# Hybrid layer: stick-breaking attention, gated linear recurrence, cross-attention, output projection

A Trainium2 kernel in raw Bass, and a series of changes to it. Each change is traced through the code, then its result is given.

The kernel walks the sequence in tiles of 128 rows with a software pipeline: `steps` calls `body(n, p)` on every engine, and `stages(n)` selects the work for tiles n + 1, n, n - 1 and n - 2. Before and during the first static steps the weights arrive as eight chunks through three `stage` buffers; the pool and vector engines find a scaling factor for each, and the scalar and vector engines write high and low parts for the products. The tensor engine projects, transposes and mixes through eight PSUM banks named `PROJ`, `SCORE`, `TURN`, `SMALL` and `HEADS`, while the scalar and vector engines evacuate them. Order across engines comes only from semaphores: `have(eng, signal, tile)` waits for a per-tile count and skips static negative tiles, and one-off signals such as `w_factor`, `w_hi`, `w_lo` and `m_done` order the start-up. A last loop, `rest`, runs under a flag and adds keys from farther tiles through the tensors kept in DRAM.

## The inputs

The reference program's inputs, by name, type and shape:

~~~text
x: float32 [1, 4096, 1024]
mem: float32 [1, 256, 1024]
norm_g: float32 [1, 1024]
w_in: float32 [1, 1024, 3072]
sb_q_g: float32 [1, 64]
sb_k_g: float32 [1, 64]
conv_w: float32 [1, 4, 256]
conv_b: float32 [1, 256]
w_rg: float32 [1, 4, 64, 64]
b_rg: float32 [1, 256]
w_ig: float32 [1, 4, 64, 64]
b_ig: float32 [1, 256]
lru_lambda: float32 [1, 256]
xa_q_g: float32 [1, 64]
xa_k_g: float32 [1, 64]
mem_g: float32 [1, 1024]
w_mem_kv: float32 [1, 1024, 512]
w_out: float32 [1, 1024, 1024]
~~~

## The kernel

This version passes the check below. Parts that the changes do not touch are left out, as marked.

~~~python
from contextlib import ExitStack
import numpy as np
import concourse.bass as bass
from concourse import mybir
F32 = mybir.dt.float32
F16 = mybir.dt.float16
BF16 = mybir.dt.bfloat16
I32 = mybir.dt.int32
U32 = mybir.dt.uint32
ALU = mybir.AluOpType
ACT = mybir.ActivationFunctionType
AX = mybir.AxisListType
RMAX = bass.bass_isa.ReduceOp.max
P = 128
EPS = 1e-6
TOP = 2.0 ** 14
XTOP = 2.0 ** 10
WTOP = 2.0 ** 14
VDOWN = 2.0 ** -20
EXPONENT = 0x7F800000
LRU_C = 8.0
def hybrid_layer(nc, x, mem, norm_g, w_in, sb_q_g, sb_k_g, conv_w, conv_b, w_rg, b_rg, w_ig, b_ig,
                 lru_lambda, xa_q_g, xa_k_g, mem_g, w_mem_kv, w_out, out):
    S, D = x.shape[1], x.shape[2]
    NT = S // P
    KD = D // P
    GC = 512
    HD = sb_q_g.shape[1]
    HS = D // 2 // HD
    HX = D // 4 // HD
    NM = mem.shape[1]
    MT = NM // P
    LW = conv_w.shape[2]
    LH = LW // P
    TAPS = conv_w.shape[1]
    ZSCALE = HD ** -0.5
    HW = 2 * P
    SEG = HW + 1
    HB = HS // 2
    G_Q, G_K, G_V, G_SG, G_LRU, G_XA = range(6)
    ORDER = [G_Q, G_K, G_XA, G_LRU, G_SG, G_V]
    OC = D // GC
# ... lines 43 to 48 left out
    q_kept = nc.dram_tensor("q_kept", (NT, P, HS // 2, P), F32, kind="Internal").ap()
    k_kept = nc.dram_tensor("k_kept", (NT, P, HS // 2, P), F32, kind="Internal").ap()
    v_kept = nc.dram_tensor("v_kept", (NT, P, 2, GC), F16, kind="Internal").ap()
    gate_kept = nc.dram_tensor("gate_kept", (NT, P, GC), F32, kind="Internal").ap()
    carry_kept = nc.dram_tensor("carry_kept", (NT, P, HS), F32, kind="Internal").ap()
    ctx = ExitStack()
    with ctx:
        def sb(name, shape, dt=F32):
            return ctx.enter_context(nc.sbuf_tensor(name, shape, dt))
        def sem(name):
            return ctx.enter_context(nc.semaphore(name))
# ... lines 60 to 147 left out
        bank = [ctx.enter_context(nc.psum_tensor(f"bank{i}", [P, GC], F32)) for i in range(8)]
        PROJ = bank[0:2]
        SCORE = bank[2:4]
        TURN = bank[4:6]
        SMALL = bank[6]
        HEADS = bank[7]
# ... lines 154 to 201 left out
        def have(eng, signal, tile, each=1, short=0, ahead_of_loop=False):
            if not isinstance(tile, int) or tile >= 0:
                eng.wait_ge(signal, each * (tile + 1) - short)
                if ahead_of_loop or (not isinstance(tile, int) and eng.engine.name in alone):
                    eng.sem_inc(passed, 1)
        def have_dma(eng, signal, tile):
            have(eng, signal, tile, 16)
        def stages(n):
            if not isinstance(n, int):
                return True, True, True, True
            return tuple(0 <= n + d < NT for d in (1, 0, -1, -2))
        def steps(eng, body):
            for n in (-1, 0, 1):
                body(n, n % 2)
            with eng.Fori(1, NT // 2 - 1) as pair:
                body(2 * pair, 0)
                body(2 * pair + 1, 1)
            for n in range(NT - 2, NT + 2):
                body(n, n % 2)
# ... lines 221 to 230 left out
        def rest(eng, row):
            eng.wait_ge(go_on_set, 1)
            flag = eng.value_load(go_on[0:1, 0:1])
            with eng.If(flag > 0):
                with eng.Fori(0, NT // 2 - 1) as r:
                    row(r + 2, 2 * r, (NT - 1) * r, r + 1)
                    row(NT - 1 - r, 2 * r + 1, (NT - 1) * r + r + 1, NT - 2 - r)
            eng.end_ifs()
        CH = 6 + OC
        STAGE = [0, 1, 2, 0, 1, 2, 1, 2]
# ... lines 241 to 243 left out
        def _(sp):
            def load_chunk(c):
                st = STAGE[c]
                before = [b for b in range(c) if STAGE[b] == st]
                if before:
                    sp.wait_ge(w_lo, before[-1] + 1)
                src = w_in_g[ORDER[c]] if c < 6 else w_out_g[c - 6]
                sp.dma_start(stage[st], src).then_inc(stage_loaded[st], 16)
            sp.dma_start(xy[:, :], x_t[0]).then_inc(x_loaded, 16)
            sp.dma_start(g_in[:, :], norm_g[0].rearrange("(k p) -> p k", p=P), allow_slow_non_contiguous=True
                         ).then_inc(gain_loaded, 16)
            load_chunk(0)
            load_chunk(1)
            load_chunk(2)
            sp.dma_start(mem_raw, mem_v).then_inc(mem_loaded, 16)
            sp.dma_start(mem_gain, mem_g[0:1, :].to_broadcast([P, D])).then_inc(mem_loaded, 16)
            sp.dma_start(kv_raw, w_kv_v).then_inc(kv_loaded, 16)
            loads = [(cb[:, :], conv_b[0].rearrange("(h p) -> p h", p=P)),
# ... lines 262 to 266 left out
            for dst, src in ((gq, sb_q_g), (gk, sb_k_g), (gxq, xa_q_g), (gxk, xa_k_g)):
                for i in range(2):
                    loads.append((dst[i * HD:(i + 1) * HD, :], src[0].rearrange("(d o) -> d o", o=1)))
            for dst, src in loads:
                sp.dma_start(dst, src, allow_slow_non_contiguous=True).then_inc(const_loaded, 16)
            sp.wait_ge(zeroed, 1)
            for dst, src in ((rg_blocks, w_rg), (ig_blocks, w_ig)):
                for b in range(LW // HD):
                    r = (b % 2) * HD
                    sp.dma_start(dst[r:r + HD, b // 2, r:r + HD], src[0, b]).then_inc(const_loaded, 16)
            n_const = 16 * (len(loads) + 2 * (LW // HD))
            consts[0] = n_const
            def keep(name, dst, src, tile, ready):
                for signal in ready:
                    have(sp, signal, tile)
                sp.dma_start(dst[tile], src).then_inc(kept[name], 16)
            def body(n, p):
                X, A, B, C = stages(n)
                q = 1 - p
                if C:
                    sp.dma_start(x_res[:, :], x_t[n - 2]).then_inc(res_loaded, 16)
                if B:
                    have_dma(sp, kept["q"], n - 2)
                    have_dma(sp, kept["k"], n - 2)
                    keep("q", q_kept, q_t[:, :, :], n - 1, [s["q_evac"]])
                    keep("k", k_kept, k_t[:, q, :, :], n - 1, [s["k_evac"]])
                    have_dma(sp, kept["carry"], n - 2)
                    keep("carry", carry_kept, carry[:, q, :], n - 1, [s["w1"]])
                if X and not (isinstance(n, int) and n < 0):
                    have(sp, s["turned_y"], n - 2)
                    have(sp, s["turned_x"], n)
                    sp.dma_start(xy[:, :], x_t[n + 1]).then_inc(x_loaded, 16)
                if isinstance(n, int) and n == 0:
                    for c in range(3, CH):
                        load_chunk(c)
                if A:
                    have_dma(sp, kept["gate"], n - 1)
                    have_dma(sp, kept["v"], n - 1)
                    keep("gate", gate_kept, gate[:, p, 0:GC], n, [s["gate_sb"]])
                    keep("v", v_kept, v_sb[:, p, :, :], n, [s["v_read"]])
                if C:
                    have(sp, s["out_ready"], n - 2)
                    sp.dma_start(out_t[n - 2], x_res[:, :]).then_inc(stored, 16)
                    have_dma(sp, stored, n - 2)
            steps(sp, body)
            def row(i, w, before, n_steps):
                for dst, src in ((q_t[:, :, :], q_kept[i]), (gate[:, 0, 0:GC], gate_kept[i]),
                                 (carry[:, 0, :], carry_kept[i]), (x_res[:, :], out_t[i])):
                    sp.dma_start(dst, src).then_inc(far_loaded, 16)
                with sp.Fori(0, n_steps) as j:
                    key = nc.s_assert_within(i - 2 - j, 0, NT - 3)
                    sp.dma_start(k_t[:, 0, :, :], k_kept[key]).then_inc(far_kv, 16)
                    sp.dma_start(v_sb[:, 0, :, :], v_kept[key]).then_inc(far_kv, 16)
                    have(sp, far["summed"], before + j)
                have(sp, far_row["result"], w)
                sp.dma_start(out_t[i], x_res[:, :]).then_inc(far_stored, 16)
                have(sp, far_stored, w, 16)
            rest(sp, row)
        @block.gpsimd
        def _(pool):
            pool.memset(ident[:, :], 0.0).then_inc(ident_zero, 1)
            pool.memset(rg_blocks[:, :, :], 0.0)
            pool.memset(ig_blocks[:, :, :], 0.0).then_inc(zeroed, 1)
            pool.memset(mhalf_c[:, :], -0.5)
            pool.memset(restart[:, :], 0.0)
            pool.memset(k_t[:, 1, :, :], 0.0)
            pool.memset(v_sb[:, 1, :, :], 0.0)
            pool.memset(h_sb[:, :, :], 0.0)
            pool.memset(conv_in[:, :, :], 0.0).then_inc(zeroed, 1)
            pool.wait_ge(zeroed, 2)
            pool.memset(restart[:, :].rearrange("p (h s) -> p h s", s=SEG)[:, :, HW:SEG], 1.0)
            pool.affine_select(out=ident[:, :], in_=ident[:, :], compare_op=ALU.not_equal, fill=1.0, base=0,
                               pattern=[[-1, P]], channel_multiplier=1).then_inc(const_made, 1)
            def chunk_max(c):
                pool.wait_ge(w_top, c + 1)
                if c:
                    pool.wait_ge(w_factor, c)
                pool.partition_all_reduce(w_max_all[:, :], w_max[:, :], P, RMAX).then_inc(w_top_all, 1)
            def memory_rows():
                pool.wait_ge(m_sq, MT)
                pool.tensor_scalar(rs_m[:, 0:MT], ss_m[:, 0:MT], 1.0 / D, EPS, ALU.mult, ALU.add).then_inc(m_mid, 1)
                pool.wait_ge(m_mid, 1)
                pool.tensor_tensor(rs_m[:, 0:MT], rs_m[:, 0:MT], mhalf_c[:, :].to_broadcast([P, MT]), ALU.pow
                                   ).then_inc(m_rs, 1)
            def memory_heads():
                pool.wait_ge(m_kv_sum, MT)
                pool.tensor_scalar(rs_m[:, :], ss_m[:, :], 1.0 / HD, EPS, ALU.mult, ALU.add).then_inc(m_mid, 1)
                pool.wait_ge(m_mid, 2)
                pool.tensor_tensor(rs_m[:, :], rs_m[:, :], mhalf_c[:, :].to_broadcast([P, MT * HX]), ALU.pow
                                   ).then_inc(m_rs, 1)
            def body(n, p):
                X, A, B, C = stages(n)
                first = isinstance(n, int) and n == 0
                if first:
                    chunk_max(0)
                    memory_rows()
                    for c in range(1, 5):
                        chunk_max(c)
                    memory_heads()
                    chunk_max(5)
                if B:
                    for half in range(2):
                        have(pool, s[f"sig{half}"], n - 1)
                        hs = slice(half * HB, half * HB + HB)
                        pool.affine_select(out=fail[:, hs, P:HW], in_=fail[:, hs, P:HW], compare_op=ALU.is_gt, fill=1.0,
                                           base=0, pattern=[[0, HB], [-1, P]], channel_multiplier=1)
                        pool.affine_select(out=take[:, hs, P:HW], in_=take[:, hs, P:HW], compare_op=ALU.is_gt, fill=0.0,
                                           base=0, pattern=[[0, HB], [-1, P]], channel_multiplier=1
                                           ).then_inc(s[f"masked{half}"], 1)
                if A:
                    have(pool, s["xq_sum"], n)
                    have(pool, s["normed"], n - 1)
                    pool.tensor_scalar(rs[:, :], ss[:, :], 1.0 / HD, EPS, ALU.mult, ALU.add).then_inc(s["rs_mid"], 1)
                    have(pool, s["rs_mid"], n)
                    pool.tensor_tensor(rs[:, :], rs[:, :], mhalf_c[:, :].to_broadcast([P, 20]), ALU.pow
                                       ).then_inc(s["rs_done"], 1)
                if first:
                    chunk_max(6)
                    chunk_max(7)
                if B:
                    have(pool, s["gates_read"], n - 1)
                    have(pool, s["conv"], n - 1, TAPS)
                    pool.tensor_tensor(in_g[:, :, :], in_g[:, :, :], xc[:, :, :], ALU.mult).then_inc(s["ui_done"], 1)
                    have(pool, s["beta_done"], n - 1)
                    have(pool, s["ui_done"], n - 1)
                    pool.tensor_tensor(in_g[:, :, :], in_g[:, :, :], beta[:, :, :], ALU.mult).then_inc(s["u_done"], 1)
                if X:
                    have(pool, s["x_sq"], n + 1)
                    have(pool, s["x_scaled"], n)
                    pool.tensor_scalar(rs_x[:, :], ss_x[:, :], 1.0 / D / XTOP ** 2, EPS / XTOP ** 2, ALU.mult, ALU.add
                                       ).then_inc(s["x_rs_mid"], 1)
                    have(pool, s["x_rs_mid"], n + 1)
                    pool.tensor_tensor(rs_x[:, :], rs_x[:, :], mhalf_c[:, :], ALU.pow).then_inc(s["x_rs"], 1)
                if first:
                    pool.wait_ge(w_lo, CH)
                    pool.memset(fail[:, :, HW:SEG], 1.0).then_inc(fail_ones, 1)
            steps(pool, body)
            pool.wait_ge(left_top, 1)
            pool.partition_all_reduce(left_all[:, :], left_max[:, :], P, RMAX).then_inc(left_top_all, 1)
        @block.scalar
        def _(act):
            def memory_rows():
                act.wait_ge(mem_loaded, 32)
                for m in range(MT):
                    act.activation(mem_t[:, 0:D // NM, :].rearrange("p k m -> p (k m)"), mem_raw[:, m, :], ACT.Square,
                                   accum_out=ss_m[:, m:m + 1]).then_inc(m_sq, 1)
                    act.wait_ge(m_sq, m + 1)
            def lru_exp():
                act.wait_ge(lam_abs, 1)
                act.activation(tiny[:, 1, :], tiny[:, 0, :], ACT.Exp, scale=-1.0).then_inc(lam_exp, 1)
            def memory_values(m):
                at = slice(m * HX * HD, (m + 1) * HX * HD)
                act.wait_ge(m_kv, m + 1)
                act.activation(mv_sb[:, m, :], SCORE[m][:, HX * HD:2 * HX * HD], ACT.Copy)
                act.activation(mk_raw[:, at], SCORE[m][:, 0:HX * HD], ACT.Copy)
                act.activation(mk_squares[:, at], SCORE[m][:, 0:HX * HD], ACT.Square).then_inc(m_kv_sq, 1)
            def chunk_high(c):
                act.wait_ge(w_factor, c + 1)
                if c < 6:
                    g = ORDER[c]
                    if g in (G_SG, G_V):
                        act.wait_ge(m_kv, MT)
                    for k in range(KD):
                        last = act.activation(w_pair[:, g, 0, k, :], stage[STAGE[c]][:, k, :], ACT.Copy,
                                              scale=g_scaled[:, c % 2, k:k + 1])
                else:
                    act.wait_ge(w_lo, 4 if c == 6 else c)
                    last = act.activation(wo_pair[:, c - 6, 0], stage[STAGE[c]], ACT.Copy, scale=g_scaled[:, c % 2, 0:1])
                last.then_inc(w_hi, 1)
            def turned_high(signal):
                for b in range(2):
                    last = act.activation(turned[:, 0, 4 * b:4 * b + 4, :], TURN[b][:, :].rearrange("p (c t) -> p c t", t=P),
                                          ACT.Copy, scale=WTOP)
                last.then_inc(signal, 1)
            def body(n, p):
                X, A, B, C = stages(n)
                q = 1 - p
                first = isinstance(n, int) and n == 0
                if first:
                    chunk_high(0)
                    memory_rows()
                    chunk_high(1)
                if B:
                    have(act, s["turned_qk"], n - 1)
                    have_dma(act, kept["k"], n - 2)
                    act.activation(k_t[:, q, :, :], TURN[1][:, :].rearrange("p (c t) -> p c t", t=P), ACT.Copy,
                                   scale=gk[:, :]).then_inc(s["k_evac"], 1)
                if A:
                    have(act, proj_done[0], n)
# ... lines 456 to 458 left out
                    act.activation(squares, PROJ[0][:, :], ACT.Square, scale=unscale[:, G_Q:G_Q + 1]
                                   ).then_inc(s["q_read"], 1)
                if first:
                    chunk_high(2)
                def sigmoids(half):
                    have(act, s[f"scores{half}"], n - 1)
                    for odd in range(2):
                        hs = slice(half * HB + odd, half * HB + HB, 2)
                        z = SCORE[odd][:, :].rearrange("p (h s) -> p h s", s=HW)
                        act.activation(fail[:, hs, 0:HW], z, ACT.Sigmoid, scale=-ZSCALE)
                        last = act.activation(take[:, hs, :], z, ACT.Sigmoid, scale=ZSCALE)
                    last.then_inc(s[f"sig{half}"], 1)
                if B:
                    if isinstance(n, int) and n == 1:
                        act.wait_ge(fail_ones, 1)
                    sigmoids(0)
                if A:
                    have(act, proj_done[1], n)
                    have(act, s["q_sum"], n)
                    act.activation(k_raw[:, :, :], PROJ[1][:, :].rearrange("p (h d) -> p h d", d=HD), ACT.Copy,
                                   scale=unscale[:, G_K:G_K + 1])
                    act.activation(squares, PROJ[1][:, :], ACT.Square, scale=unscale[:, G_K:G_K + 1]
                                   ).then_inc(s["k_read"], 1)
                if first:
                    chunk_high(3)
                    for m in range(MT):
                        memory_values(m)
                    lru_exp()
                    chunk_high(4)
                if B:
                    sigmoids(1)
                if A:
                    have(act, proj_done[2], n)
                    have(act, s["k_sum"], n)
                    have(act, s["y_mixed"], n - 2)
                    u = unscale[:, G_XA:G_XA + 1]
                    act.activation(xq_raw[:, :, :], PROJ[0][:, 0:HX * HD].rearrange("p (h d) -> p h d", d=HD), ACT.Copy,
                                   scale=u)
                    act.activation(squares[:, 0:HX * HD], PROJ[0][:, 0:HX * HD], ACT.Square, scale=u)
                    act.activation(gate[:, p, D - HX * HD:D], PROJ[0][:, HX * HD:GC], ACT.Sigmoid, scale=u
                                   ).then_inc(s["xa_read"], 1)
                if first:
                    chunk_high(5)
                if B:
                    have(act, s["gates_done"], n - 1)
                    have(act, s["h_done"], n - 2)
                    for g, (dst, bias) in enumerate(((rec_g, brg), (in_g, big))):
                        for h in range(LH):
                            at = (g * LH + h) * P
                            last = act.activation(dst[:, h, :], SMALL[:, at:at + P], ACT.Sigmoid, bias=bias[:, h:h + 1])
                    last.then_inc(s["gates_read"], 1)
                if C:
                    have(act, s["turned_y"], n - 2)
                    for b in range(2):
                        last = act.activation(y_hi[:, 4 * b:4 * b + 4, :], TURN[b][:, :].rearrange("p (k t) -> p k t", t=P),
                                              ACT.Copy)
                    last.then_inc(s["y_hi_done"], 1)
                if B:
                    have(act, s["gates_read"], n - 1)
                    if isinstance(n, int) and n == 1:
                        act.wait_ge(lam_done, 1)
                    for h in range(LH):
                        act.activation(tanh_l[:, h, :], rec_g[:, h, :], ACT.Tanh, scale=rate[:, h:h + 1])
                        last = act.activation(decay[:, h, :], rec_g[:, h, :], ACT.Exp, scale=rate[:, h:h + 1])
# ... lines 523 to 535 left out
                if A:
                    have(act, proj_done[3], n)
                    u = unscale[:, G_LRU:G_LRU + 1]
                    act.activation(lx_raw[:, :], PROJ[1][:, 0:LW], ACT.Copy, scale=u)
                    act.activation(gate[:, p, D // 2:D // 2 + LW], PROJ[1][:, LW:GC], ACT.Sigmoid, scale=u
                                   ).then_inc(s["lru_read"], 1)
                if first:
                    chunk_high(6)
                def weights_high(turned_done, evac_done):
                    have(act, turned_done, n - 1)
                    have(act, s["xq_sum"], n if A else n - 1)
                    if X:
                        have(act, s["x_sq"], n + 1)
                    turned_high(evac_done)
# ... lines 550 to 569 left out
                if X:
# ... lines 571 to 574 left out
                    last.then_inc(s["x_hi_done"], 1)
                if first:
                    chunk_high(7)
            steps(act, body)
            def row(i, w, before, n_steps):
# ... lines 580 to 595 left out
        def _(dve):
            def lru_start():
                dve.wait_ge(const_loaded, consts[0])
                dve.scalar_tensor_tensor(tiny[:, 0, :], lam[:, :], -1.0, lam[:, :], ALU.mult, ALU.max).then_inc(lam_abs, 1)
            def lru_rate():
                dve.wait_ge(lam_exp, 1)
                count = [0]
                def lam_next(ins):
                    count[0] += 1
                    ins.then_inc(lam_step, 1)
                    dve.wait_ge(lam_step, count[0])
# ... lines 607 to 618 left out
            def memory_scale():
                dve.wait_ge(m_rs, 1)
                dve.wait_ge(mem_loaded, 32)
                for m in range(MT):
                    dve.scalar_tensor_tensor(mem_raw[:, m, :], mem_raw[:, m, :], rs_m[:, m:m + 1], mem_gain,
                                             ALU.mult, ALU.mult).then_inc(m_scaled, 1)
            w_count = [0]
            def w_next(ins):
                w_count[0] += 1
                ins.then_inc(w_step, 1)
                dve.wait_ge(w_step, w_count[0])
            def chunk_top(c):
                st = STAGE[c]
                dve.wait_ge(stage_loaded[st], 16 * STAGE[:c + 1].count(st))
                w_next(dve.tensor_reduce(row_max[:, :], stage[st], AX.X, ALU.max, apply_absolute_value=True))
                if c == 0:
                    dve.wait_ge(gain_loaded, 16)
                if c < 6:
                    w_next(dve.tensor_tensor(row_max[:, :], row_max[:, :], g_in[:, :], ALU.mult))
                if c:
                    dve.wait_ge(w_top_all, c)
                dve.tensor_reduce(w_max[:, :], row_max[:, :], AX.X, ALU.max, apply_absolute_value=True).then_inc(w_top, 1)
            def chunk_factor(c):
                dve.wait_ge(w_top_all, c + 1)
# ... lines 643 to 672 left out
            def memory_turned(m):
                dve.wait_ge(m_turned, m + 1)
                for b in range(2):
                    last = dve.tensor_copy(mem_t[:, 4 * b:4 * b + 4, m * P:(m + 1) * P],
                                           TURN[b][:, :].rearrange("p (k t) -> p k t", t=P))
                last.then_inc(m_evac, 1)
            def memory_keys():
                for m in range(MT):
                    dve.wait_ge(m_kv_sq, m + 1)
                    at = slice(m * HX * HD, (m + 1) * HX * HD)
                    dve.tensor_reduce(ss_m[:, m * HX:(m + 1) * HX], mk_squares[:, at].rearrange("p (h d) -> p h d", d=HD),
                                      AX.X, ALU.add).then_inc(m_kv_sum, 1)
            def memory_keys_norm():
                dve.wait_ge(m_rs, 2)
                heads = mk_raw.rearrange("p (h d) -> p h d", d=HD)
                dve.tensor_tensor(heads, heads, rs_m[:, :].unsqueeze(2).to_broadcast([P, MT * HX, HD]), ALU.mult
                                  ).then_inc(m_kv_norm, 1)
            def memory_keys_turned():
                dve.wait_ge(m_k_turned, 1)
                for m in range(MT):
                    last = dve.tensor_scalar(mk_t[:, :, m * P:(m + 1) * P],
                                             SMALL[:, m * 2 * P:(m + 1) * 2 * P].rearrange("p (c t) -> p c t", t=P),
                                             gxk[:, :], None, ALU.mult)
                last.then_inc(m_done, 1)
            def turned_low(signal):
                for b in range(2):
                    last = dve.scalar_tensor_tensor(turned[:, 1, 4 * b:4 * b + 4, :],
                                                    TURN[b][:, :].rearrange("p (c t) -> p c t", t=P), WTOP,
                                                    turned[:, 0, 4 * b:4 * b + 4, :], ALU.mult, ALU.subtract)
                last.then_inc(signal, 1)
            def body(n, p):
                X, A, B, C = stages(n)
                q = 1 - p
                first = isinstance(n, int) and n == 0
                def next_chunk(c):
                    chunk_factor(c)
                    chunk_top(c + 1)
                    chunk_low(c)
# ... lines 711 to 737 left out
                def head_sums(signal, done, at, heads):
                    have(dve, signal, n)
                    dve.tensor_reduce(ss[:, at:at + heads],
                                      squares[:, 0:heads * HD].rearrange("p (h d) -> p h d", d=HD), AX.X, ALU.add
                                      ).then_inc(done, 1)
                def stick(half):
                    have(dve, s[f"masked{half}"], n - 1)
                    flat = fail_g[:, half * HB * SEG:(half + 1) * HB * SEG][:, ::-1]
                    dve.tensor_tensor_scan(flat, flat, restart[:, ::-1], 1.0, ALU.mult, ALU.max
                                           ).then_inc(s[f"scan{half}"], 1)
                    have(dve, s[f"scan{half}"], n - 1)
                    hs = slice(half * HB, half * HB + HB)
                    if half == 0:
                        have_dma(dve, kept["carry"], n - 2)
                    dve.tensor_copy(carry[:, q, hs], fail[:, hs, 0])
                    dve.tensor_tensor(take[:, hs, :], take[:, hs, :], fail[:, hs, 1:SEG], ALU.mult
                                      ).then_inc(s[f"w{half}"], 1)
                def silu(signal, done, src, cols, group):
                    have(dve, signal, n)
                    dve.scalar_tensor_tensor(gate[:, p, cols], src, unscale[:, group:group + 1], gate[:, p, cols],
                                             ALU.mult, ALU.mult).then_inc(done, 1)
# ... lines 759 to 810 left out
                if B:
                    have(dve, s["tanh_done"], n - 1)
                    dve.tensor_scalar(beta[:, :, :], tanh_l[:, :, :], -1.0, 1.0, ALU.mult, ALU.add).then_inc(s["beta_steps"], 1)
                    have(dve, s["beta_steps"], n - 1, 3, 2)
                    dve.reciprocal(beta[:, :, :], beta[:, :, :]).then_inc(s["beta_steps"], 1)
# ... lines 816 to 861 left out
                if C:
                    have(dve, out_done[0], n - 2)
                    have_dma(dve, res_loaded, n - 2)
                    dve.scalar_tensor_tensor(x_res[:, 0:GC], PROJ[0][:, :], y_un[:, p, 0:1], x_res[:, 0:GC],
                                             ALU.mult, ALU.add).then_inc(s["out0_read"], 1)
                if B:
                    have(dve, s["mixed"], n - 1)
# ... lines 869 to 899 left out
                if C:
                    have(dve, out_done[1], n - 2)
                    dve.scalar_tensor_tensor(x_res[:, GC:D], PROJ[1][:, :], y_un[:, p, 1:2], x_res[:, GC:D],
                                             ALU.mult, ALU.add).then_inc(s["out_ready"], 1)
            steps(dve, body)
            dve.wait_ge(s["left_done"], NT)
# ... lines 906 to 908 left out
            def row(i, w, before, n_steps):
# ... lines 910 to 912 left out
                with dve.Fori(0, n_steps) as j:
                    u = before + j
                    have(dve, far["sigmoids"], u)
                    dve.tensor_copy(fail[:, :, P], carry[:, 0, :]).then_inc(far["ends"], 1)
                    for h in range(HS):
                        flat = fail[:, h, 0:P][:, ::-1]
# ... lines 919 to 927 left out
                    have(dve, far["summed"], u)
                    dve.tensor_tensor(xy[:, 0:GC], xy[:, 0:GC], HEADS[:, :], ALU.add).then_inc(far["added"], 1)
                    have(dve, far["added"], u)
                dve.scalar_tensor_tensor(xy[:, 0:GC], xy[:, 0:GC], unscale[:, G_V:G_V + 1], gate[:, 0, 0:GC],
                                         ALU.mult, ALU.mult).then_inc(far_row["gated"], 1)
                have(dve, far_row["gated"], w)
                dve.tensor_reduce(y_max[:, :], xy[:, 0:GC], AX.X, ALU.max, apply_absolute_value=True).then_inc(far_row["steps"], 1)
                have(dve, far_row["steps"], w, 4, 3)
                dve.tensor_scalar(y_max[:, :], y_max[:, :], 1e-30, None, ALU.max).then_inc(far_row["steps"], 1)
# ... lines 937 to 948 left out
                for c in range(OC):
                    part = x_res[:, c * GC:(c + 1) * GC]
                    last = dve.scalar_tensor_tensor(part, PROJ[c][:, :], y_un[:, 0, c:c + 1], part, ALU.mult, ALU.add)
                last.then_inc(far_row["result"], 1)
            rest(dve, row)
        @block.tensor
        def _(pe):
            pe.wait_ge(const_made, 1)
            def memory_product():
                for m in range(MT):
                    pe.wait_ge(m_scaled, m + 1)
                    if m:
# ... lines 961 to 967 left out
                pe.wait_ge(kv_loaded, 16)
                for m in range(MT):
                    pe.wait_ge(m_evac, m + 1)
                    for k in range(KD):
# ... lines 972 to 974 left out
            def memory_keys_turn():
                pe.wait_ge(m_kv_norm, 1)
                for c in range(MT * HX // 2):
                    last = pe.transpose(SMALL[:, c * P:(c + 1) * P], mk_raw[:, c * P:(c + 1) * P], ident[:, :])
                last.then_inc(m_k_turned, 1)
            def pair_product(dst, hi, lo, pair, done):
                for k in range(KD):
                    pe.matmul(dst, hi[:, k, :], pair[:, 0, k, :], start=k == 0, stop=False)
                    pe.matmul(dst, hi[:, k, :], pair[:, 1, k, :], start=False, stop=False)
                    last = pe.matmul(dst, lo[:, k, :], pair[:, 0, k, :], start=False, stop=k == KD - 1)
                last.then_inc(done, 1)
            def body(n, p):
                X, A, B, C = stages(n)
                q = 1 - p
                static = isinstance(n, int)
                def project(c, free):
                    if not A:
                        return
                    if static and n == 0:
                        pe.wait_ge(w_lo, c + 1)
                    for signal, tile in free:
                        have(pe, signal, tile)
                    pair_product(PROJ[c % 2][:, :], x_hi, x_lo, w_pair[:, ORDER[c]], proj_done[c])
                def turn(src, dst):
                    pe.transpose(dst, src, ident[:, :])
                if A:
                    have(pe, s["x_hi_done"], n)
                    have(pe, s["x_lo_done"], n)
                if B:
                    have(pe, s["normed"], n - 1)
                    have(pe, s["lru_read"], n - 1)
                    have(pe, s["y_mixed"], n - 2)
                    have(pe, s["p_act"], n - 2)
                    have(pe, s["p_dve"], n - 2)
                    for c in range(4):
                        turn(q_raw[:, 2 * c:2 * c + 2, :].rearrange("p h d -> p (h d)"), TURN[0][:, c * P:(c + 1) * P])
                    for c in range(4):
                        turn(k_raw[:, 2 * c:2 * c + 2, :].rearrange("p h d -> p (h d)"), TURN[1][:, c * P:(c + 1) * P])
                    for c in range(2):
                        turn(xq_raw[:, 2 * c:2 * c + 2, :].rearrange("p h d -> p (h d)"), SMALL[:, c * P:(c + 1) * P])
                    for c in range(LH):
                        pe_last = pe.transpose(SMALL[:, (2 + c) * P:(3 + c) * P], lx_raw[:, c * P:(c + 1) * P], ident[:, :])
                    pe_last.then_inc(s["turned_qk"], 1)
                project(0, [(s["gate_sb"], n - 1)])
                def scores(half):
                    for h in range(half * HB, half * HB + HB):
                        r = slice((h % 2) * HD, (h % 2 + 1) * HD)
                        at = ((h // 2) % 2) * HW
                        z = SCORE[h % 2]
                        pe.matmul(z[:, at:at + P], q_t[r, h // 2, :], k_t[r, p, h // 2, :], start=True, stop=True)
                        last = pe.matmul(z[:, at + P:at + HW], q_t[r, h // 2, :], k_t[r, q, h // 2, :], start=True, stop=True)
                    last.then_inc(s[f"scores{half}"], 1)
                if B:
                    have(pe, s["q_evac"], n - 1)
                    have(pe, s["k_evac"], n - 1)
                    have(pe, s["p_done"], n - 2)
                    scores(0)
                project(1, [(s["v_read"], n - 1)])
                if B:
                    have(pe, s["sig0"], n - 1)
                    scores(1)
                if static and n == 0:
                    memory_product()
                project(2, [(s["q_read"], n)])
                if B:
                    have(pe, s["sig1"], n - 1)
                    have(pe, s["xqc_evac"], n - 1)
                    if static and n == 1:
                        pe.wait_ge(m_done, 1)
                    for h in range(HX):
                        r = slice((h % 2) * HD, (h % 2 + 1) * HD)
                        last = pe.matmul(SCORE[h % 2][:, (h // 2) * NM:(h // 2 + 1) * NM], xq_t[r, h // 2, :],
                                         mk_t[r, h // 2, :], start=True, stop=True)
                    last.then_inc(s["xa_scores"], 1)
                    have(pe, s["conv"], n - 1, TAPS)
                    for g, blocks in enumerate((rg_blocks, ig_blocks)):
                        for h in range(LH):
                            at = (g * LH + h) * P
                            last = pe.matmul(SMALL[:, at:at + P], blocks[:, h, :], xc[:, h, :], start=True, stop=True)
                    last.then_inc(s["gates_done"], 1)
                if C:
                    have(pe, s["y_scaled"], n - 2)
                    if B:
                        have(pe, s["q_evac"], n - 1)
                        have(pe, s["k_evac"], n - 1)
                    else:
                        have(pe, s["p_act"], n - 2)
# ... lines 1062 to 1065 left out
                project(3, [(s["k_read"], n)])
                def turn_weights(src, signal):
                    for i in range(8):
                        last = pe.transpose(TURN[i // 4][:, (i % 4) * P:(i % 4 + 1) * P],
                                            src[:, i // 2, (i % 2) * P:(i % 2 + 1) * P], ident[:, :])
                    last.then_inc(signal, 1)
                def weigh(half_heads, signal):
                    for i in range(4):
                        cols = slice((half_heads * 4 + i) * HD, (half_heads * 4 + i + 1) * HD)
                        for own in range(2):
                            hi, lo = turned[:, 0, 2 * i + own, :], turned[:, 1, 2 * i + own, :]
                            v = v_sb[:, q if own else p, :, cols]
                            pe.matmul(HEADS[:, cols], hi, v[:, 0, :], start=own == 0, stop=False)
                            pe.matmul(HEADS[:, cols], hi, v[:, 1, :], start=False, stop=False)
                            last = pe.matmul(HEADS[:, cols], lo, v[:, 0, :], start=False, stop=own == 1)
                    last.then_inc(signal, 1)
# ... lines 1082 to 1086 left out
                project(4, [(s["gate_x"], n)])
                if static and n == 0:
                    memory_keys_turn()
                if B:
# ... lines 1091 to 1109 left out
                if B:
# ... lines 1111 to 1113 left out
                    for h in range(HX):
                        for m in range(MT):
                            pe.matmul(SMALL[:, h * HD:(h + 1) * HD], turned_f32[:, MT * h + m, :],
                                      mv_sb[:, m, h * HD:(h + 1) * HD], start=m == 0, stop=m == MT - 1)
                    have(pe, s["h_done"], n - 1)
                    for h in range(LH):
                        last = pe.transpose(SMALL[:, (2 + h) * P:(3 + h) * P], h_sb[:, h, :], ident[:, :])
                    last.then_inc(s["mixed"], 1)
                if X:
                    have(pe, s["x_scaled"], n + 1)
                    if A and not B:
                        have(pe, s["x_lo_done"], n)
                    for k in range(KD):
# ... lines 1127 to 1169 left out
_INS = ["x", "mem", "norm_g", "w_in", "sb_q_g", "sb_k_g", "conv_w", "conv_b", "w_rg", "b_rg", "w_ig", "b_ig",
        "lru_lambda", "xa_q_g", "xa_k_g", "mem_g", "w_mem_kv", "w_out"]
def kernel(**inputs):
# ... lines 1173 to 1176 left out
    for name in _INS:
        a = np.ascontiguousarray(inputs[name])
        arrays[f"in_{name}"] = a
        args.append(nc.dram_tensor(f"in_{name}", a.shape, mybir.dt.from_np(a.dtype), kind="ExternalInput").ap())
    shape = inputs["x"].shape
    args.append(nc.dram_tensor("out_0", shape, F32, kind="ExternalOutput").ap())
# ... lines 1183 to 1186 left out
~~~

## The check

Each version is built for the chip and then run in the instruction-level simulator with its race detector on. The run must end, and the outputs must be finite and agree with the reference within bounds. A version can fail by a data race (a PSUM bank conflict among them), a semaphore race, a deadlock, NaN or inf, wrong values, a read of memory that it has not written, or a refusal by the build. The simulator fills memory that was never written with NaN and refuses most reads of bytes that still belong to an earlier tile.

## Change 1, to the kernel above

~~~diff
--- before.py
+++ after.py
@@ -358,12 +358,12 @@
                 X, A, B, C = stages(n)
                 first = isinstance(n, int) and n == 0
                 if first:
-                    chunk_max(0)
+                    chunk_max(1)
                     memory_rows()
-                    for c in range(1, 5):
-                        chunk_max(c)
+                    chunk_max(2)
+                    chunk_max(3)
                     memory_heads()
-                    chunk_max(5)
+                    chunk_max(4)
                 if B:
                     for half in range(2):
                         have(pool, s[f"sig{half}"], n - 1)
@@ -381,8 +381,7 @@
                     pool.tensor_tensor(rs[:, :], rs[:, :], mhalf_c[:, :].to_broadcast([P, 20]), ALU.pow
                                        ).then_inc(s["rs_done"], 1)
                 if first:
-                    chunk_max(6)
-                    chunk_max(7)
+                    chunk_max(5)
                 if B:
                     have(pool, s["gates_read"], n - 1)
                     have(pool, s["conv"], n - 1, TAPS)
@@ -398,13 +397,37 @@
                     have(pool, s["x_rs_mid"], n + 1)
                     pool.tensor_tensor(rs_x[:, :], rs_x[:, :], mhalf_c[:, :], ALU.pow).then_inc(s["x_rs"], 1)
                 if first:
+                    chunk_max(6)
+                    chunk_max(7)
                     pool.wait_ge(w_lo, CH)
-                    pool.memset(fail[:, :, HW:SEG], 1.0).then_inc(fail_ones, 1)
+                    pool.memset(fail_g[:, 0:HS * SEG], 1.0).then_inc(fail_ones, 1)
+            chunk_max(0)
             steps(pool, body)
             pool.wait_ge(left_top, 1)
             pool.partition_all_reduce(left_all[:, :], left_max[:, :], P, RMAX).then_inc(left_top_all, 1)
         @block.scalar
         def _(act):
+            loads = [(g_in[:, :], norm_g[0].rearrange("(k p) -> p k", p=P)),
+                     (cb[:, :], conv_b[0].rearrange("(h p) -> p h", p=P)),
+                     (brg[:, :], b_rg[0].rearrange("(h p) -> p h", p=P)),
+                     (big[:, :], b_ig[0].rearrange("(h p) -> p h", p=P)),
+                     (lam[:, :], lru_lambda[0].rearrange("(h p) -> p h", p=P))]
+            for h in range(LH):
+                loads.append((cw[:, h, :], conv_w[0, :, h * P:(h + 1) * P].rearrange("j p -> p j")))
+            for dst, src in ((gq, sb_q_g), (gk, sb_k_g), (gxq, xa_q_g), (gxk, xa_k_g)):
+                for i in range(2):
+                    loads.append((dst[i * HD:(i + 1) * HD, :], src[0].rearrange("(d o) -> d o", o=1)))
+            dst, src = loads.pop(0)
+            act.dma_start(dst, src, allow_slow_non_contiguous=True).then_inc(gain_loaded, 16)
+            for dst, src in loads:
+                act.dma_start(dst, src, allow_slow_non_contiguous=True).then_inc(const_loaded, 16)
+            act.wait_ge(zeroed, 1)
+            for dst, src in ((rg_blocks, w_rg), (ig_blocks, w_ig)):
+                for b in range(LW // HD):
+                    r = (b % 2) * HD
+                    act.dma_start(dst[r:r + HD, b // 2, r:r + HD], src[0, b]).then_inc(const_loaded, 16)
+            n_const = 16 * (len(loads) + 2 * (LW // HD))
+            consts[0] = n_const
             def memory_rows():
                 act.wait_ge(mem_loaded, 32)
                 for m in range(MT):
~~~

The change reorders the GPSIMD chunk_max calls, hoisting chunk_max(0) ahead of steps, widens the fail_ones memset to fail_g[:, 0:HS * SEG], and issues the gain and constant loads from the scalar queue while sync keeps its own. Two things are to be checked: whether the waits on gain_loaded and const_loaded cover every DMA writing those buffers, and whether each reordered chunk_max wait can be met without a cycle.

The sync queue still issues the load of `g_in[:, :]` from `norm_g[0]` as its second DMA, adding 16 to `gain_loaded`. The new code pops the same pair from `loads` and issues it first on the scalar queue, adding another 16. Neither engine waits before its issue, and the Trainium skill's page "DMA: Bandwidth & Descriptors" lets only a completion semaphore order two DMAs. Two writes of all of `g_in` are therefore unordered. The equal source bytes do not make this harmless: `chunk_top(0)` waits for 16 of 32 increments, and eight engines of each DMA can supply them with half the partitions unwritten.

`const_loaded` has the same fault, since both queues load `cb`, `gq` and `rg_blocks`; the `g_in` loads precede those on both queues and meet first.

The `chunk_max` calls still run from 0 to 7, waiting for `w_top` at c + 1 and `w_factor` at c. Both `g_in` writes stand ahead of any wait in other streams, so no pool order separates them, and they race.

Verdict: it fails with a data race.

Result: the version failed with a data race.

~~~text
RaceCondition: Single-core race (core 0)
WRITE(g_in) without proper synchronization with prior op WRITE(g_in) that updates gain_loaded to 16, but this WRITE only waited on gain_loaded >= 0. Both are SDMA packets (numbered per (queue, engine) ring, over the whole run, in the order their producers registered them): prior is packets on HWDGE queue of Activation (qActDynamicHW) engines 0,1,2,3,4,5,6,7,8,9,10,11,12,13,14,15 (#0 on engine 0); current is packets on HWDGE queue of SP (qSPDynamicHW) engines 0,1,2,3,4,5,6,7,8,9,10,11,12,13,14,15 (#1 on engine 0): different DMA queues, and nothing but a waited semaphore orders packets across qu [cut]
[cut]
~~~

## Change 2, to the kernel above

~~~diff
--- before.py
+++ after.py
@@ -1039,8 +1039,6 @@
                 if B:
                     have(pe, s["sig1"], n - 1)
                     have(pe, s["xqc_evac"], n - 1)
-                    if static and n == 1:
-                        pe.wait_ge(m_done, 1)
                     for h in range(HX):
                         r = slice((h % 2) * HD, (h % 2 + 1) * HD)
                         last = pe.matmul(SCORE[h % 2][:, (h // 2) * NM:(h // 2 + 1) * NM], xq_t[r, h // 2, :],
~~~

The change removes the tensor engine's wait on m_done at n == 1, ahead of the matmuls that multiply xq_t by mk_t. Two things are to be checked: whether the remaining waits order memory_keys_turned's writes of mk_t before those matmuls read it, and whether its reads of SMALL are ordered before the tensor engine's later writes to that bank.

`memory_keys_turned` issues MT `dve.tensor_scalar` instructions, each reading 256 columns of `SMALL` and writing the matching part of `mk_t`, so one completion covers both. At n == 1 the tensor engine's first writes to `SMALL` are the transposes of `xq_raw` into columns 0:256 and `lx_raw` into 256:512. The removed wait stood behind those transposes, `scores(0)`, `project(1)`, `scores(1)` and `project(2)`, so it never ordered them. The printed kernel is race-free with correct keys, which requires the vector reads to finish before these overwrites. That order comes from waits in front of the transposes, and the diff keeps all of them. The `xq_t` matmuls come later in the same stream, so the same waits cover the `mk_t` writes.

`memory_keys_turn` fills `SMALL` at n == 0, and `m_k_turned` releases the vector reads. The transposes are the first writes to that bank at n == 1, ordered as shown. The gate products into `SMALL[:, at:at + P]` and the `h_sb` transposes stand behind them on the same engine, so they also follow the reads.

Verdict: it passes the check.

Result: the version passed the check.

## Change 3, to the kernel above

~~~diff
--- before.py
+++ after.py
@@ -1003,6 +1003,8 @@
                 if B:
                     have(pe, s["normed"], n - 1)
                     have(pe, s["lru_read"], n - 1)
+                    if static and n == 1:
+                        pe.wait_ge(m_done, 1)
                     have(pe, s["y_mixed"], n - 2)
                     have(pe, s["p_act"], n - 2)
                     have(pe, s["p_dve"], n - 2)
~~~

The change adds a tensor-engine wait on m_done at n == 1, before the transposes of q_raw, k_raw, xq_raw and lx_raw, and keeps the later wait. Two things are to be checked: whether the vector engine reaches memory_keys_turned without anything the tensor engine issues after the new wait, and whether memory_keys_turned's reads of SMALL are ordered before the xq_raw and lx_raw transposes write it.

At n == 1 the new wait stands behind the waits on `x_hi_done`, `x_lo_done`, `normed` and `lru_read`. Behind it, `y_mixed`, `p_act` and `p_dve` have tile -1, which `have` skips. Eight transposes into `TURN` follow without an increment, then those into `SMALL`, the last carrying `turned_qk`. `memory_keys_turned` reads the `SMALL` columns that these overwrite. The printed kernel has no `m_done` wait before them, yet is race-free with correct keys, so the waits in front of them already imply that the vector reads have completed. All those waits precede the new line. The increment of `m_done` rides on the last of those reads, so the count is 1 without later tensor work; `m_k_turned` came from n == 0.

The `xq_raw` transposes write `SMALL` columns 0:256 and the `lx_raw` ones 256:512. The earlier waits order the vector reads before both, and `m_done` adds a direct edge, since the PSUM page of the Trainium skill has engine-attached increments fire on completion. Nothing printed lowers the count, and the kept wait is met as in the printed kernel.

Verdict: it passes the check.

Result: the version passed the check.
